# A change to a kernel

A Trainium2 kernel in raw Bass. Each change is traced through the code before it is run; then its result is given, and at the end why.

## The inputs

From the reference program:

~~~python
D_MODEL = 1024
BATCH = 1
SEQ = 512
DEPTH = 2
GRID_W = 64
Q_BLOCK = 128
NORM_EPS = 1e-6
ROPE_THETA = 10000.0
HY_D = 256
HY_ORDER = 2
HY_EMB = 33
HY_BANDS = (HY_EMB - 1) // 2
HY_FILTER_HIDDEN = 64
HY_DECAY_TARGET = 1e-2
HY_FAST_DECAY_PCT = 0.3
HY_SLOW_DECAY_PCT = 1.5
GQA_HEADS = 8
GQA_KV_HEADS = 2
GQA_HEAD_DIM = 64
MLA_HEADS = 4
MLA_Q_RANK = 256
MLA_KV_RANK = 128
MLA_NOPE_DIM = 64
MLA_ROPE_DIM = 32
MLA_V_DIM = 64
D_MIX = HY_D + GQA_HEADS * GQA_HEAD_DIM + MLA_HEADS * MLA_V_DIM
D_FF = 2816
IN_SPLITS = ((HY_ORDER + 1) * HY_D, GQA_HEADS * GQA_HEAD_DIM, GQA_KV_HEADS * GQA_HEAD_DIM,
             GQA_KV_HEADS * GQA_HEAD_DIM, MLA_Q_RANK, MLA_KV_RANK, MLA_ROPE_DIM)
D_IN = 1952
kernel_name = 'hybrid_hyena_gqa_mla_encoder'
F32 = jnp.float32
~~~

The reference program's inputs, by name, type and shape:

~~~text
x: float32 [1, 512, 1024]
mix_pre_norm: float32 [2, 1024]
w_in: float32 [2, 1024, 1952]
hy_conv_w: float32 [2, 3, 768]
hy_conv_b: float32 [2, 768]
hy_filt_w1: float32 [2, 33, 64]
hy_filt_b1: float32 [2, 64]
hy_filt_freq1: float32 [2, 64]
hy_filt_w2: float32 [2, 64, 64]
hy_filt_b2: float32 [2, 64]
hy_filt_freq2: float32 [2, 64]
hy_filt_w3: float32 [2, 64, 1024]
hy_skip: float32 [2, 2, 256]
gqa_q_norm: float32 [2, 64]
gqa_k_norm: float32 [2, 64]
mla_q_a_norm: float32 [2, 256]
mla_w_uq: float32 [2, 256, 384]
mla_kv_a_norm: float32 [2, 128]
mla_w_ukv: float32 [2, 128, 512]
hy_out_norm: float32 [2, 256]
gqa_out_norm: float32 [2, 512]
mla_out_norm: float32 [2, 256]
w_out: float32 [2, 1024, 1024]
mix_post_norm: float32 [2, 1024]
ffn_pre_norm: float32 [2, 1024]
w_up: float32 [2, 1024, 5632]
ffn_conv_w: float32 [2, 3, 5632]
ffn_conv_b: float32 [2, 5632]
w_down: float32 [2, 2816, 1024]
ffn_post_norm: float32 [2, 1024]
~~~

## The kernel

This version passes the check below. Parts that the changes do not touch are left out, as marked.

~~~python
from contextlib import ExitStack
import concourse.bass as bass
import numpy as np
from concourse import mybir
F32 = mybir.dt.float32
F32R = mybir.dt.float32r
ACT = mybir.ActivationFunctionType
ALU = mybir.AluOpType
AX = mybir.AxisListType
P = 128
DM, T, DEPTH = 1024, 512, 2
DC = DM // P
TC = T // P
GRID_W = 64
EPS = 1e-6
HD, HEMB, HHID = 256, 33, 64
GH, GKV, GD = 8, 2, 64
MH, MQR, MKVR, MN, MR, MV = 4, 256, 128, 64, 32, 64
MD = MN + MR
DFF = 2816
FC = DFF // P
D_IN = 3 * HD + GH * GD + 2 * GKV * GD + MQR + MKVR + MR
NF = T // 2
WIN = -(-D_IN // P)
# ... lines 25 to 31 left out
ITEM = 8
I_OUT = WIN
I_UP = I_OUT + DC
I_DOWN = I_UP + 2 * FC
DOWN_PARTS = [(0, FC % ITEM)] + [(k, ITEM) for k in range(FC % ITEM, FC, ITEM)]
ITEMS = I_DOWN + DC * len(DOWN_PARTS)
assert DEPTH == 2 and DEPTH * HHID == P
# ... lines 39 to 51 stand in the diff
def chunk(q, half, c):
    return 2 * (c + 1) if q == 0 else (2 * q + half) * DC + c + 1
PM = {}
_at = 0
for _name, _n in (("mix_pre", DC), ("hy_w", 18), ("hy_b", 6), ("skip", 4), ("mqa", 2), ("mkva", 1),
                  ("g_out", DC), ("mix_post", DC), ("ffn_pre", DC), ("ffn_post", DC), ("gq", 1), ("gk", 1)):
    PM[_name] = _at
    _at += _n
PM_A = _at
PM["ffn_w0"], PM["ffn_w1"], PM["ffn_w2"], PM["ffn_b"] = P, P + 2 * FC, 2 * P, 2 * P + 2 * FC
PM_ROWS = [PM_A, 4 * FC, 4 * FC]
PML = 3 * P
# ... lines 64 to 66 left out
class Chain:
    def __init__(self, eng, sem):
        self.eng, self.sem, self.n = eng, sem, 0
    def do(self, ins):
        ins.then_inc(self.sem, 1)
        self.n += 1
    def join(self):
        self.eng.wait_ge(self.sem, self.n)
def build(nc, a, out):
    ctx = ExitStack()
    with ctx:
# ... lines 78 to 81 left out
        xT = sb("xT", [P, DC, T])
# ... lines 83 to 85 left out
        ident = sb("ident", [P, P])
# ... lines 87 to 98 left out
        pm = sb("pm", [P, DEPTH * PML])
# ... lines 100 to 103 left out
        with ExitStack() as s:
            gh = sb("gh", [P, DC, T], F32R, s)
# ... lines 106 to 118 left out
        with ExitStack() as s:
            xio = sb("xio", [P, TC, DM], F32, s)
            pstage = sb("pstage", [P, 3 * DEPTH, P], F32, s)
# ... lines 122 to 125 left out
            fbf = sb("fbf", [P, 4], F32, s)
# ... lines 127 to 136 left out
        with ExitStack() as s:
            TF = sb("TF", [P, 2, 2, T], F32, s)
            TI = sb("TI", [P, 2, 4, NF], F32, s)
            KP = sb("KP", [P, 2, 2, T], F32, s)
            KM = sb("KM", [P, 2, 2, T], F32, s)
            with ExitStack() as s2:
                win = sb("win", [P, 2, 4, HD], F32, s2)
# ... lines 144 to 178 left out
        Q2 = [q2[:, 0, :], q2[:, 1, :], q2c[:]]
        KMLA = [ka[:, 0, :], kb[:, 0, :], ka[:, 1, :], kb[:, 1, :]]
        ysave = probT0
        groot = [rbc[:], cv[:, 1, :], rbc[:]]
# ... lines 183 to 191 stand in the diff
                "evac", "conv1", "conv_done", "nsq", "nstat", "nstd", "nrm", "nperm", "roped", "vtr", "vcopy", "khi", "klo",
                "fc_mm", "fc_done", "fd_mm", "fd_copy", "fd_done",
                "ha_mm", "hu_copy", "he_mm", "ho_mm", "he_copy", "h_prod", "hc_mm", "h_done",
                "q2hi", "q2lo", "m_hi", "n_tile", "nmax", "shift", "s_tile", "p_ready", "summed", "pv", "den_mm", "den_inv",
# ... lines 196 to 203 left out
        def one(w, lay):
            return w[bass.ds(lay, 1)]
        SQ_BANKS = [(2, 6), (0, 1)]
        STAT_BANK = [0, 2]
# ... lines 208 to 225 left out
        SCALE = MD ** -0.5
        @block.sync
        def _(sp):
            tok = a["x"].rearrange("b (c p) d -> p (b c) d", p=P)
            sp.dma_start(ident[:], a["c_ident"]).then_inc(S["ident_in"], 16)
            w_in = a["w_in"].rearrange("l (c p) n -> l p c n", p=P)
# ... lines 232 to 234 left out
            def item(lay, n, src, tiles=ITEM, cols=P):
                slot = item.slot
                item.slot = 1 - slot
                sp.wait_ge(S["lo_ready"], lay * ITEMS + n + 1)
                dst = raw[:, slot, :].rearrange("p (c n) -> p c n", n=P)[:, 0:tiles, 0:cols]
                sp.dma_start(dst, src.rearrange("o p c n -> (o p) c n")).then_inc(S[f"raw{slot}"], 16)
            item.slot = 0
            def swap_halves(lay, k):
                x = qf[:, k, :] if k < C_K - C_Q else cv[:, 0, :]
                sp.wait_ge(S["nrm"], lay * 7 + k + 1)
                if k >= 2:
                    sp.wait_ge(S["roped"], lay * 6 + k - 1)
                half = GD // 2
                for b in range(P // half):
                    o = b + 1 - 2 * (b % 2)
                    sp.dma_start(SWAP[k % 2][b * half:(b + 1) * half, :], x[o * half:(o + 1) * half, :]
                                 ).then_inc(S[f"sw_in{k % 2}"], 16)
            def x_quarter(i):
# ... lines 253 to 258 stand in the diff
                sp.dma_start(fst[i:i + 1, :], a[n].rearrange("(o l) n -> o (l n)", o=1)).then_inc(S["fconst_in"], 16)
            x_quarter(1)
            x_quarter(2)
            item(0, 0, w_in[0:1, :, :, 0:P])
            x_quarter(3)
            sp.wait_ge(S["const_ok"], 1)
# ... lines 265 to 273 stand in the diff
                    (PM["mix_post"], 0, a["mix_post_norm"]), (PM["ffn_pre"], 0, a["ffn_pre_norm"]),
                    (PM["ffn_post"], 0, a["ffn_post_norm"]),
                    (0, 1, a["ffn_conv_w"][:, 0, :]), (2 * FC, 1, a["ffn_conv_w"][:, 1, :]),
                    (0, 2, a["ffn_conv_w"][:, 2, :]), (2 * FC, 2, a["ffn_conv_b"])]
            for row, tile, v in rows:
                sp.dma_start(stage[row:row + v.shape[1] // P, tile, :, :],
                             v.rearrange("l (k p) -> k l p", p=P)).then_inc(S["par_in"], 16)
            for n, m in (("gqa_q_norm", "gq"), ("gqa_k_norm", "gk")):
# ... lines 282 to 307 stand in the diff
                        if i + j >= C_Q + 4:
                            swap_halves(lay, i + j - C_Q - 4)
                for i in range(WIN - 2, WIN):
                    w = min(P, D_IN - i * P)
                    item(lay, i, w_in[bass.ds(lay, 1), :, :, i * P:i * P + w], cols=w)
                    if i == C_K + 4:
                        swap_halves(lay, 4)
                sp.wait_ge(S["h_prod"], lay * 2 + 2)
                uq = a["mla_w_uq"][lay].rearrange("(c p) (h n) -> c p h n", p=P, h=MH)
                for c in range(2):
                    sp.dma_start(uqr[:, c, 0:MH * MN].rearrange("p (h n) -> p h n", h=MH), uq[c, :, :, 0:MN]
# ... lines 319 to 329 left out
                sp.wait_ge(S["evac"], lay * WIN + WIN)
                for half in range(2):
                    to, src = MN + half * MR // 2, MN + (1 - half) * MR // 2
                    sp.dma_start(krs[to:to + MR // 2, :], kr[src:src + MR // 2, :]).then_inc(S["kr_in"], 16)
                sp.wait_ge(S["q_roped"], lay + 1)
                for hh in range(MH):
                    for half in range(2):
                        to, src = MN + half * MR // 2, (half * MH + hh) * MR // 2
                        sp.dma_start(mqf[to:to + MR // 2, hh, :], qpe[src:src + MR // 2, :]).then_inc(S["mq_in"], 16)
                sp.wait_ge(S["roped"], lay * 6 + 6)
                for hh in range(MH):
                    sp.dma_start(mkf[MN:MD, hh, :], kr[MN:MD, :]).then_inc(S["mk_in"], 16)
# ... lines 342 to 358 left out
            for half in range(2):
                for c in range(0, DC, 2):
                    cols, at = slice(c * P, (c + 2) * P), slice(half * TC // 2, (half + 1) * TC // 2)
                    sp.wait_ge(S["o_copy"], half * DC + c + 2)
                    sp.dma_start(res[:, at, cols], xout[:, at, cols]).then_inc(S["out_sem"], 16)
            sp.wait_ge(S["out_sem"], 16 * DC)
        @block.gpsimd
        def _(pool):
            nc.gpsimd.memset(raw[:], 0.0).then_inc(S["raw_ok"], 1)
            pool.wait_ge(S["raw_ok"], 1)
            nc.gpsimd.tensor_scalar(ones_r[:], raw[:, 0, 0:P], 0.0, 1.0, ALU.mult, ALU.add).then_inc(S["lo_ready"], 2)
# ... lines 370 to 372 left out
            nc.gpsimd.memset(pad[:], 0.0).then_inc(S["const_ok"], 1)
            def lo(g, slot):
                pool.wait_ge(S["hi_ready"], g + 1)
                h, l = (xh[:], xl[:]) if third(0, g) else (wh[:, slot, :], wl[:, slot, :])
                nc.gpsimd.tensor_tensor(l, raw[:, slot, :], h.bitcast(F32), ALU.subtract).then_inc(S["lo_ready"], 1)
            def add(lay, b):
                last = (lay, b) == (DEPTH - 1, 1)
                for half in range(2):
                    for c in range(DC):
# ... lines 382 to 385 left out
                        nc.gpsimd.tensor_tensor(x, x, tb[:, c, HALF[half]], ALU.add).then_inc(S["x_new"], 1)
            lo(0, 0)
            lo(1, 1)
            pool.wait_ge(S["x_first"], DC)
            pool.sem_inc(S["x_new"], 2 * DC)
            for lay in range(DEPTH):
# ... lines 392 to 394 left out
                def q_lo(h):
                    half = h % 2
                    rows, other = slice(half * GD, (half + 1) * GD), slice((1 - half) * GD, (2 - half) * GD)
# ... lines 398 to 400 left out
                def shift(h):
# ... lines 402 to 404 left out
                    nc.gpsimd.tensor_tensor(diag[:, h % 2, :].rearrange("p (c n) -> p c n", c=TC),
                                            ident[:].unsqueeze(1).to_broadcast([P, TC, P]),
                                            nm[:, h % 2, :].unsqueeze(2).to_broadcast([P, TC, P]),
                                            ALU.mult).then_inc(S["shift"], 1)
                pool.wait_ge(S["lo_ready"], lay * ITEMS + I_OUT + 2)
# ... lines 410 to 435 left out
        def _(act):
            A = nc.scalar.activation
            def hi(lay, n, slot):
                act.wait_ge(S[f"raw{slot}"], lay * (8 * ITEMS) + n * 8 + (16 - 8 * slot))
                act.wait_ge(S["pe_item"], freed(lay, n))
                A(xh[:] if third(lay, n) else wh[:, slot, :], raw[:, slot, :], ACT.Copy).then_inc(S["hi_ready"], 1)
            C = Chain(act, S["act_self"])
            def inverse_root(dst, tmp, src, width, bias=True):
                if bias:
                    C.do(A(tmp, src, ACT.Ln, bias=eps[:, 0:1], scale=1.0 / width))
                else:
                    C.do(A(tmp, src, ACT.Ln))
                C.join()
                return A(dst, tmp, ACT.Exp, scale=-0.5 if bias else -1.0)
# ... lines 450 to 465 stand in the diff
                    A(ps[:, SQ_BANKS[q % 2][c % 2], :], xT[:, c, :], ACT.Square).then_inc(S["xsq"], 1)
            def prep_root(q):
                act.wait_ge(S["xstat"], q + 1)
                inverse_root(rbc[:], std[:], ps[:, SQ_BANKS[q % 2][0], :], DM).then_inc(S["rbc_ready"], 1)
            def ysquare(lay, b, m):
                if m >= 2:
                    act.wait_ge(S["ysq_used"], (lay * 2 + b) * (DC - 1) + m - 1)
                A(sq[:, m % 2, :], ps[:, m, :], ACT.Square).then_inc(S["ysq"], 1)
                if m < 4:
                    A(ysave[:, m, :], ps[:, m, :], ACT.Copy).then_inc(S["ycopy"], 1)
            def last_square(lay, b, half):
# ... lines 477 to 480 left out
                else:
                    act.wait_ge(S["pe_item"], lay * ITEMS + (I_UP if b == 0 else ITEMS) + 2)
                A(sq[:, m % 2, HALF[half]], ps[:, LAST_BANK[b][half], HALF[half]], ACT.Square).then_inc(S["ysq"], 1)
            def post(lay, b, half):
                act.wait_ge(S["stat_post"], (lay * 2 + b) * 2 + half + 1)
                inverse_root(rr[:, 0, HALF[half]], std[:, HALF[half]], ps[:, STAT_BANK[b], HALF[half]], DM
                             ).then_inc(S["rms_post"], 1)
            def new_stream(lay, b, n):
                q, off = lay * 2 + b + 1, (lay + b) * PML + PM["mix_pre" if b else "ffn_pre"]
# ... lines 490 to 492 left out
                prep(q, off, 0, range(4))
                post(lay, b, 1)
                prep(q, off, 0, range(4, DC))
                hi(lay, n, 0)
                prep(q, off, 1, range(DC))
                prep_squares(q, lay, n)
                prep_root(q)
# ... lines 500 to 523 stand in the diff
                    return pm[:, bass.ds(col + (PM[name] + i), 1)]
                def conv1(i):
                    act.wait_ge(S["evac"], lay * WIN + i + 1)
                    A(uc[:, i, :], pad[:, i % 2, 1:T + 1], ACT.Identity, scale=par("hy_w", 6 + i),
                      bias=par("hy_b", i)).then_inc(S["conv1"], 1)
                nsq_n = [0]
                def squares(i, src):
# ... lines 531 to 535 left out
                    A(sq[:, k % 2, :], src, ACT.Square).then_inc(S["nsq"], 1)
# ... lines 537 to 541 left out
                def khi():
                    act.wait_ge(S["roped"], lay * 6 + 5)
                    for kv in range(GKV):
                        rows = slice(kv * GD, (kv + 1) * GD)
                        for half in range(2):
                            A(ka[half * GD:(half + 1) * GD, kv, :], cv[rows, 0, :], ACT.Copy, scale=GD ** -0.5).then_inc(S["khi"], 1)
                def q_hi(h):
                    rows = slice((h % 2) * GD, (h % 2 + 1) * GD)
                    if h >= 3:
                        act.wait_ge(S["s_tile"], lay * N_TILES + TC * (h - 2))
                    A(Q2[h % 3][rows, :], qf[rows, h // 2, :], ACT.Copy).then_inc(S["q2hi"], 1)
                def filt_copy(k):
# ... lines 554 to 556 left out
                    A(yt[:, 0, :], ps[:, 4 + 2 * (k % 2), :], ACT.Copy).then_inc(S["fd_copy"], 1)
                def u_copy(o):
                    act.wait_ge(S["ha_mm"], lay * 2 + o + 1)
                    A(ut[:].rearrange("p (b c) d -> p b (c d)", b=2), ps[:, 4:6, :], ACT.Copy).then_inc(S["hu_copy"], 1)
# ... lines 561 to 570 stand in the diff
                    i = t - 1
                    if t == 11:
                        u_copy(1)
                    if 0 <= i < C_Q:
# ... lines 575 to 596 left out
                    if t == C_K + 4:
# ... lines 598 to 602 left out
                        for dst, src in ((uqh, uqr), (ukh, ukr)):
                            A(dst[:], src[:], ACT.Copy).then_inc(S["mhi"], 1)
                act.wait_ge(S["h_done"], lay * 2 + 2)
                act.wait_ge(S["nrm"], lay * 7 + 6)
                A(cqh[:], cq[:], ACT.Copy).then_inc(S["mhi"], 1)
                def group_square(k):
# ... lines 609 to 612 left out
                    A(sq[:, k % 2, :], src[:, k - c0, :], ACT.Square).then_inc(S["gsq"], 1)
# ... lines 614 to 619 left out
                def group_hi(g):
                    src, _, n, c0 = GROUPS[g]
                    for c in range(n):
                        act.wait_ge(S["y_norm"], lay * DC + c0 + c + 1)
                        A(yh[:, c0 + c, :], src[:, c, :], ACT.Copy).then_inc(S["ygh"], 1)
                def bank7(k):
                    kind, i = B7[k]
                    dst, scale = (mqf, 1.0) if kind == "n" else (mkf, SCALE)
                    act.wait_ge(S["b7_full"], lay * len(B7) + k + 1)
                    A(dst[0:MN, 2 * i, :], ps[0:MN, 7, :], ACT.Copy, scale=scale)
                    A(dst[0:MN, 2 * i + 1, :], ps[MN:2 * MN, 7, :], ACT.Copy, scale=scale).then_inc(S["b7_free"], 1)
                def mla_hi(i):
# ... lines 632 to 637 left out
                    A(KMLA[i][0:MD, :], mkf[0:MD, i, :], ACT.Copy).then_inc(S["m_hi"], 1)
                    A(Q2[h % 3][0:MD, :], mqf[0:MD, i, :], ACT.Copy).then_inc(S["m_hi"], 1)
                def exp(h, sc):
# ... lines 641 to 644 left out
                    A(probT[h % 4][:, sc, :], ps[:, S_BANK(h, sc), :], ACT.Exp).then_inc(S["p_ready"], 1)
# ... lines 646 to 651 left out
                act.wait_ge(S["pe_item"], lay * ITEMS + I_OUT + 2)
                for h in range(HEADS):
# ... lines 654 to 671 left out
                    if h == 1:
                        act.wait_ge(S["nrm"], lay * 7 + 7)
                        A(ckh[:], ckv[:], ACT.Copy).then_inc(S["mhi"], 1)
# ... lines 675 to 702 left out
                for m in range(DC - 1):
                    act.wait_ge(S["pe_item"], lay * ITEMS + I_OUT + m + 3)
# ... lines 705 to 710 left out
                for j in range(FC):
                    r = lay * FC + j
                    def tap(k):
                        act.wait_ge(S["f_evac"], r * 2 + k + 1)
                        A(cv[:, k, :], pad[:, k, 1:T + 1], ACT.Identity,
                          scale=pm[:, bass.ds(col + j + (PM["ffn_w1"] + k * FC), 1)],
                          bias=pm[:, bass.ds(col + j + (PM["ffn_b"] + k * FC), 1)]).then_inc(S["f_conv1"], 1)
# ... lines 718 to 722 left out
                    A(gact[:], cv[:, 0, :], ACT.Gelu_apprx_tanh).then_inc(S["f_gelu"], 1)
# ... lines 724 to 726 left out
                    A(fh[:, j:j + 1, :], fprod[:].rearrange("p (o t) -> p o t", o=1), ACT.Copy).then_inc(S["f_hi"], 1)
                tables("natural_log_exp_and_others")
                for m in range(DC):
# ... lines 730 to 733 left out
                    if m < DC - 1:
                        act.wait_ge(S["pe_item"], lay * ITEMS + I_DOWN + 3 * m + 2 + 3)
# ... lines 736 to 740 left out
            def turned(half, cs):
                for c in cs:
                    act.wait_ge(S["o_tr"], half * DC + c + 1)
                    A(xout[:, half * TC // 2:(half + 1) * TC // 2, c * P:(c + 1) * P],
                      ps[:, c % 2, 0:T // 2].rearrange("p (t n) -> p t n", t=TC // 2), ACT.Copy).then_inc(S["o_copy"], 1)
            last_square(DEPTH - 1, 1, 0)
            post(DEPTH - 1, 1, 0)
            last_square(DEPTH - 1, 1, 1)
            turned(0, range(2))
            post(DEPTH - 1, 1, 1)
            turned(0, range(2, DC))
            turned(1, range(DC))
        @block.tensor
        def _(pe):
# ... lines 755 to 761 stand in the diff
                if c % 2 == 0:
# ... lines 763 to 786 stand in the diff
            def stat_post(lay, b, half):
                bank, cols = STAT_BANK[b], HALF[half]
                if half == 0:
                    pe.wait_ge(S["ysq_used"], (lay * 2 + b + 1) * (DC - 1))
# ... lines 791 to 793 left out
                mm(ps[:, bank, cols], ones, acc[:, cols], start=True, stop=False)
                pe.wait_ge(S["ysq"], (lay * 2 + b) * (DC + 1) + DC + half)
                mm(ps[:, bank, cols], ones, sq[:, (DC - 1) % 2, cols], start=False, stop=True).then_inc(S["stat_post"], 1)
            def weights(lay, n):
                return (xh[:], xl[:]) if third(lay, n) else (wh[:, n % 2, :], wl[:, n % 2, :])
            def triple(lay, n, k, bank, cols, rh, rl, kx, start, stop):
# ... lines 800 to 804 left out
            def item_ready(lay, n):
                pe.wait_ge(S["hi_ready"], lay * ITEMS + n + 1)
                pe.wait_ge(S["lo_ready"], lay * ITEMS + n + 3)
            def last_item(lay, b, n, tile_n, rh, rl, k0, start):
                item_ready(lay, n)
                for half in range(2):
# ... lines 811 to 815 left out
                    ins.then_inc(S["pe_item" if half else "y_half"], 1)
                stat_post(lay, b, 1)
            def tiles(lay, n, slot, bank, tile_n, rh, rl, k0, start, stop, cols=P, gate=None, ks=None):
                g = lay * ITEMS + n
                pe.wait_ge(S["hi_ready"], g + 1)
                pe.wait_ge(S["lo_ready"], g + 3)
                for k in ks or range(tile_n):
                    if gate:
                        gate(k)
                    w_hi, w_lo = (w[:, k * P:k * P + cols] for w in weights(lay, n))
                    x_hi, x_lo = rh[:, k0 + k, :], rl[:, k0 + k, :]
                    mm(ps[0:cols, bank, :], w_hi, x_hi, start=start and k == 0, stop=False)
                    mm(ps[0:cols, bank, :], w_hi, x_lo, start=False, stop=False)
                    ins = mm(ps[0:cols, bank, :], w_lo, x_hi, start=False, stop=stop and k == tile_n - 1)
# ... lines 830 to 837 stand in the diff
                    for k in range(DC + lag):
                        if k < DC:
                            pe.wait_ge(S["gh_ready"], chunk(q, half, k))
                            pe.wait_ge(S["gl_ready"], chunk(q, half, k))
# ... lines 842 to 847 stand in the diff
            for lay in range(DEPTH):
                def item(t):
                    if 3 <= t < WIN - 2:
                        pe.wait_ge(S["evac"], lay * WIN + (t - 2 if t < 5 else t - 1))
                    cols = min(P, D_IN - t * P)
                    def gate(k):
                        if t == 2 and k == (6 if lay else 4):
                            x_stat(lay * 2)
                        if t == WIN - 1 and k in (2, 3):
                            peaks(0, [k])
                    tiles(lay, t, t % 2, W_BANK[t], DC, gh, gl, 0, True, True, cols, gate)
                def filt_taps(j):
                    par_, c = divmod(j, 2)
                    if j == 0:
                        pe.wait_ge(S["filt_in"], lay * 16 + 16)
                        pe.wait_ge(S["w3_in"], 16 * 2 * DEPTH)
                    if j >= 2:
                        pe.wait_ge(S["fc_done"], lay * 4 + j - 1)
                    b = 4 + 2 * (j % 2)
                    rows = slice(lay * HHID, (lay + 1) * HHID)
                    w = w3[rows, :].rearrange("k (o d n) -> k d o n", o=2, d=2)
                    t0 = 2 * P * c + par_
                    for d in range(2):
                        lo = t0 + 1 - d
                        ins = mm(ps[:, b + d, :].rearrange("p (o n) -> p o n", o=2), h2[rows, lo:lo + 2 * P - 1:2], w[:, d, :, :],
                                 start=True, stop=True)
                    ins.then_inc(S["fc_mm"], 1)
                def filt_spec(k):
                    b = 4 + 2 * (k % 2)
                    if k == 0:
                        pe.wait_ge(S["tab_in"], lay * 32 + 32)
# ... lines 879 to 920 left out
                def stat(k, chunks, weights, first_sq):
                    pe.wait_ge(S["nsq"], lay * 8 + first_sq + len(chunks))
                    pe.wait_ge(S["const_in"], 16 * 2)
# ... lines 924 to 928 left out
                def peaks(h, tiles_):
                    for qc in tiles_:
                        cols = slice(qc * P, (qc + 1) * P)
# ... lines 932 to 947 left out
                        mm(ps[:, N_BANK(h, qc), :], q, k, start=True, stop=True).then_inc(S["n_tile"], 1)
                def scores(h, sc):
# ... lines 950 to 960 left out
                    keys = slice(sc * P, (sc + 1) * P)
                    if h < GH:
                        mm(ps[:, bank, :], ka[:, h // 4, keys], Q2[h % 3], start=True, stop=False)
                        mm(ps[:, bank, :], kb[:, h // 4, keys], Q2[h % 3], start=False, stop=False)
                    else:
                        mm(ps[:, bank, :], mkf[0:MD, h - GH, keys], mqf[0:MD, h - GH, :], start=True, stop=False)
                    if sc == 0:
# ... lines 968 to 975 stand in the diff
                        filt_spec(3)
                    if t == 6:
                        h_turn(0)
# ... lines 979 to 983 left out
                        h_forward(1)
                    if t == 14:
                        h_inverse(1)
# ... lines 987 to 992 stand in the diff
                        filt_taps(2)
                        filt_taps(3)
                    if t == 4:
# ... lines 996 to 1023 left out
                def group(g):
# ... lines 1025 to 1027 left out
                    mm(ps[:, 7, :], ones, acc[:], start=True, stop=True).then_inc(S["gstat"], 1)
                def bank7(k):
# ... lines 1030 to 1047 left out
                    else:
                        cols = slice(i * P, (i + 1) * P)
# ... lines 1050 to 1144 left out
                for m in range(DC):
                    if m == 2:
                        pe.wait_ge(S["f_evac"], lay * 2 * FC + 2 * FC)
                    for i, (k0, n) in enumerate(DOWN_PARTS):
# ... lines 1149 to 1158 left out
                        else:
# ... lines 1160 to 1165 left out
                            ins.then_inc(S["pe_item"], 1)
            for half in range(2):
                for c in range(DC):
                    if c % 2:
                        pe.wait_ge(S["x_new"], 4 * DEPTH * DC + (half * DC + c + 1) // 2)
# ... lines 1171 to 1180 left out
        def _(dve):
            V = Chain(dve, dve_self)
            tt, ts, stt = nc.vector.tensor_tensor, nc.vector.tensor_scalar, nc.vector.scalar_tensor_tensor
            copy = nc.vector.tensor_copy
            def operand_lo(q, off, c, half=0):
                cols = HALF[half] if q else slice(0, T)
                dve.wait_ge(S["gh_ready"], chunk(q, half, c))
                stt(out=gl[:, c, cols], in0=xT[:, c, cols], scalar=pm[:, bass.ds(off + c, 1)], in1=gh[:, c, cols].bitcast(F32),
                    op0=ALU.mult, op1=ALU.subtract).then_inc(S["gl_ready"], 1 if q else 2)
            def ysum(lay, b, m):
# ... lines 1191 to 1193 left out
                else:
                    dve.wait_ge(S["ysq_used"], (lay * 2 + b) * (DC - 1) + m)
                    tt(acc[:], acc[:], sq[:, m % 2, :], ALU.add).then_inc(S["ysq_used"], 1)
            def xsum(q):
                for c in range(DC):
                    dve.wait_ge(S["xsq"], q * DC + c + 1)
                    x2 = ps[:, SQ_BANKS[q % 2][c % 2], :]
                    if c == 0:
                        copy(acc[:], x2).then_inc(S["xsq_used"], 1)
                    else:
                        dve.wait_ge(S["xsq_used"], q * DC + c)
                        tt(acc[:], acc[:], x2, ALU.add).then_inc(S["xsq_used"], 1)
            def step(lay, b, c, half):
                cols = HALF[half]
# ... lines 1208 to 1212 left out
                stt(out=tb[:, c, cols], in0=y, scalar=pm[:, bass.ds(gain, 1)], in1=rr[:, 0, cols],
                    op0=ALU.mult, op1=ALU.mult).then_inc(S["t_ready"], 1)
            def own_add(lay, b, c, half, done):
                dve.wait_ge(S["t_ready"], ((lay * 2 + b) * 2 + half) * DC + c + 1)
                x = xT[:, c, HALF[half]]
                tt(x, x, tb[:, c, HALF[half]], ALU.add).then_inc(S[done], 1)
            def new_stream(lay, b):
                q, off = lay * 2 + b + 1, (lay + b) * PML + PM["mix_pre" if b else "ffn_pre"]
                for half in range(2):
                    dve.wait_ge(S["rms_post"], (lay * 2 + b) * 2 + half + 1)
                    for c in range(DC + 2):
                        if c < DC:
                            step(lay, b, c, half)
                            if c == half == 0:
                                own_add(lay, b, 0, 0, "x_new")
                        if c >= 2:
                            operand_lo(q, off, c - 2, half)
# ... lines 1230 to 1232 left out
                    for c in range(0, DC, 2):
                        step(lay, 1, c, half)
                        step(lay, 1, c + 1, half)
                        own_add(lay, 1, c, half, "x_own")
# ... lines 1237 to 1243 stand in the diff
                V.do(ts(n, n, -MAGIC, None, ALU.add))
                V.join()
                for part in PI2:
                    V.do(stt(out=x, in0=n, scalar=-part, in1=x, op0=ALU.mult, op1=ALU.add))
                    V.join()
                ts(x, x, PI, -PI, ALU.min, ALU.max).then_inc(S["f_arg"], 1)
# ... lines 1250 to 1261 stand in the diff
                    return pm[rows, bass.ds(col + (PM[name] + i), 1)]
                def evac(t, dst, rows=P):
                    dve.wait_ge(S["pe_item"], lay * ITEMS + t + 3)
                    if 2 <= t < C_Q:
                        dve.wait_ge(S["conv_done"], lay * 6 + t - 1)
                    if t == C_MKR:
                        stt(out=dst, in0=ps[0:rows, W_BANK[t], :], scalar=SCALE, in1=rbc[0:rows, :], op0=ALU.mult,
                            op1=ALU.mult).then_inc(S["evac"], 1)
                    else:
                        tt(dst, ps[0:rows, W_BANK[t], :], rbc[0:rows, :], ALU.mult).then_inc(S["evac"], 1)
                def conv(i):
# ... lines 1273 to 1276 left out
                    stt(out=u, in0=pad[:, i % 2, 2:T + 2], scalar=par("hy_w", 12 + i), in1=u, op0=ALU.mult,
                        op1=ALU.add).then_inc(S["conv_done"], 1)
                def taps(j):
                    dve.wait_ge(S["fc_mm"], lay * 4 + j + 1)
                    if j:
                        dve.wait_ge(S["fc_done"], lay * 4 + j)
                    b = 4 + 2 * (j % 2)
                    for d in range(2):
                        w = win[:, d, j, :].unsqueeze(1).to_broadcast([P, 2, HD])
                        V.do(tt(yt[:, d, :].rearrange("p (o n) -> p o n", o=2),
                                ps[:, b + d, :].rearrange("p (o n) -> p o n", o=2), w, ALU.mult))
                    V.join()
                    V.do(tt(hsum[:, j, :], yt[:, 0, :], yt[:, 1, :], ALU.add))
                    tt(hdif[:, j, :], yt[:, 0, :], yt[:, 1, :], ALU.subtract).then_inc(S["fc_done"], 1)
                    V.join()
# ... lines 1292 to 1320 left out
                def h_gate(o):
# ... lines 1322 to 1330 left out
                    tt(uc[:, 1, :], uc[:, 1, :], uc[:, 3 + 2 * o, :], ALU.mult).then_inc(S["h_done"], 1)
# ... lines 1332 to 1342 left out
                def rotate(k, x):
                    dve.wait_ge(S[f"sw_in{k % 2}"], (lay * (3 - k % 2) + k // 2 + 1) * 64)
                    dve.wait_ge(S["const_in"], 16 * 2)
# ... lines 1346 to 1350 left out
                    tt(x, yt[:, 0, :], yt[:, 1, :], ALU.add).then_inc(S["roped"], 1)
                def klo():
                    for kv in range(GKV):
                        rows = slice(kv * GD, (kv + 1) * GD)
                        for half in range(2):
                            dve.wait_ge(S["khi"], lay * 4 + 2 * kv + 2)
                            stt(out=kb[half * GD:(half + 1) * GD, kv, :], in0=cv[rows, 0, :], scalar=GD ** -0.5,
                                in1=ka[rows, kv, :].bitcast(F32), op0=ALU.mult, op1=ALU.subtract).then_inc(S["klo"], 1)
# ... lines 1359 to 1369 left out
                def row_sums(h):
                    dve.wait_ge(S["p_ready"], lay * N_TILES + (h + 1) * TC)
                    if h >= 2:
# ... lines 1373 to 1383 stand in the diff
                        spectrum(2)
                        spectrum(3)
                    if t == 10:
# ... lines 1387 to 1407 left out
                    elif t == C_MKV:
                        evac(t, ckv[:])
                    elif t == C_MKR:
# ... lines 1411 to 1416 stand in the diff
                        taps(3)
                    if 0 <= t - 1 < C_Q:
                        conv(t - 1)
# ... lines 1420 to 1442 left out
                def group_sum(k):
# ... lines 1444 to 1449 left out
                    else:
                        dve.wait_ge(S["gsq_used"], lay * DC + k)
                        tt(acc[:], acc[:], sq[:, k % 2, :], ALU.add).then_inc(S["gsq_used"], 1)
                def group_norm(g):
                    src, _, n, c0 = GROUPS[g]
                    dve.wait_ge(S["gstd"], lay * 3 + g + 1)
                    for c in range(n):
                        stt(out=src[:, c, :], in0=src[:, c, :], scalar=par("g_out", c0 + c), in1=groot[g], op0=ALU.mult,
                            op1=ALU.mult).then_inc(S["y_norm"], 1)
# ... lines 1459 to 1463 left out
                def rotate_kr():
                    rows = slice(MN, MD)
# ... lines 1466 to 1469 left out
                    tt(kr[rows, :], yt[rows, 0, :], yt[rows, 1, :], ALU.add).then_inc(S["roped"], 1)
                    V.join()
                def bank7(k):
# ... lines 1473 to 1475 left out
                    if kind == "pe":
# ... lines 1477 to 1481 left out
                        tt(qpe[:], yt[:, 0, :], yt[:, 1, :], ALU.add).then_inc(S["q_roped"], 1)
# ... lines 1483 to 1485 left out
                def pair_out(p):
# ... lines 1487 to 1491 left out
                    tt(dst, ps[:, 5 + p % 2, :], rr[:, p % 2, :], ALU.mult).then_inc(S["y_pair"], 1)
# ... lines 1493 to 1545 left out
                for j in range(FC):
                    r = lay * FC + j
                    def f_evac(k):
                        dve.wait_ge(S["pe_item"], lay * ITEMS + j * 2 + (I_UP + k + 3))
# ... lines 1550 to 1575 left out
def constants():
# ... lines 1577 to 1579 left out
    rows, cols = np.divmod(np.arange(T), GRID_W)
# ... lines 1581 to 1603 left out
    lo, hi = np.log(1e-2) / 1.5, np.log(1e-2) / 0.3
# ... lines 1605 to 1608 left out
    c["c_win"] = np.ascontiguousarray(np.stack([tiles(window), tiles(late)], 1))
# ... lines 1610 to 1636 left out
~~~

## The check

Each version is built for the chip and then run in the instruction-level simulator with its race detector on. The run must end, and the outputs must be finite and agree with the reference within bounds. A version can fail by a data race, a semaphore race, a deadlock, NaN or inf, wrong values, a read of memory that it has not written, or a refusal by the build. The simulator fills memory that was never written with NaN and refuses most reads of bytes that still belong to an earlier tile.

## Change 1, to the kernel above

~~~diff
--- before.py
+++ after.py
@@ -39,13 +39,13 @@
 assert I_OUT % 2 == 0 and I_UP % 2 == 0 and I_DOWN % 2 == 0 and ITEMS % 2 == 0
 def third(lay, n):
     lay, n = lay + n // ITEMS, n % ITEMS
-    return n in (I_OUT + DC - 1, I_UP + 2, ITEMS - 1) or (n == 2 and lay > 0)
+    return n in (2, I_OUT + DC - 1, I_UP + 2, ITEMS - 1)
 def freed(lay, n):
     lay, n = lay + n // ITEMS, n % ITEMS
     g = lay * ITEMS + n
-    if n in (I_OUT + DC - 1, ITEMS - 1, I_UP + 1, I_UP + 4) or (lay > 0 and n in (1, 4)):
+    if n in (I_OUT + DC - 1, ITEMS - 1, I_UP + 1, I_UP + 4, 4) or (lay > 0 and n == 1):
         return g - 1
-    if n == I_UP + 2 or (lay > 0 and n == 2):
+    if n in (2, I_UP + 2):
         return g
     return g + 1
 HALF = [slice(0, T // 2), slice(T // 2, T)]
@@ -183,9 +183,9 @@
         ps = ctx.enter_context(nc.psum_tensor("ps", [P, 8, T], F32))
         S = {}
         for name in (
-                "ident_in", "fconst_in", "fw2_in", "const_in", "x_in0", "x_in1", "x_in2", "x_in3", "par_in", "w3_in",
+                "ident_in", "fconst_in", "fw2_in", "const_in", "x_in0", "x_in1", "x_in2", "x_in3", "pre_in", "par_in", "w3_in",
                 "filt_in", "tab_in", "mla_in", "raw0", "raw1", "sw_in0", "sw_in1", "kr_in", "mk_in", "mq_in", "out_sem",
-                "raw_ok", "const_ok", "x_tr", "x_first", "fst_tr", "par_tr", "par_ok", "f_mm", "f_arg", "f_sin",
+                "raw_ok", "const_ok", "x_tr", "x_first", "fst_tr", "pre_tr", "pre_ok", "par_tr", "par_ok", "f_mm", "f_arg", "f_sin",
                 "hi_ready", "lo_ready", "pe_item",
                 "x_new", "gh_ready", "gl_ready", "xsq", "xsq_used", "xstat", "rbc_ready",
                 "y_half", "x_own", "ysq", "ysq_used", "ycopy", "stat_post", "rms_post", "t_ready",
@@ -253,6 +253,9 @@
                 cols = slice(i * DM // 4, (i + 1) * DM // 4)
                 sp.dma_start(xio[:, :, cols], tok[:, :, cols]).then_inc(S[f"x_in{i}"], 16)
             x_quarter(0)
+            stage = pstage[:].rearrange("p (l t) n -> p t l n", t=3)
+            sp.dma_start(stage[PM["mix_pre"]:PM["mix_pre"] + DC, 0, :, :],
+                         a["mix_pre_norm"].rearrange("l (k p) -> k l p", p=P)).then_inc(S["pre_in"], 16)
             sp.dma_start(zT[:], a["c_z"]).then_inc(S["fconst_in"], 16)
             sp.dma_start(fw1[:], a["hy_filt_w1"].rearrange("l k n -> k l n")).then_inc(S["fconst_in"], 16)
             for i, n in enumerate(("hy_filt_b1", "hy_filt_freq1", "hy_filt_b2", "hy_filt_freq2")):
@@ -265,9 +268,9 @@
             for l in range(DEPTH):
                 at = slice(l * HHID, (l + 1) * HHID)
                 sp.dma_start(fw2[at, at], a["hy_filt_w2"][l]).then_inc(S["fw2_in"], 16)
-            stage = pstage[:].rearrange("p (l t) n -> p t l n", t=3)
+            item(0, 1, w_in[0:1, :, :, P:2 * P])
             g0 = PM["g_out"]
-            rows = [(PM["mix_pre"], 0, a["mix_pre_norm"]), (PM["hy_w"], 0, a["hy_conv_w"].rearrange("l k n -> l (k n)")),
+            rows = [(PM["hy_w"], 0, a["hy_conv_w"].rearrange("l k n -> l (k n)")),
                     (PM["hy_b"], 0, a["hy_conv_b"]), (PM["skip"], 0, a["hy_skip"].rearrange("l k n -> l (k n)")),
                     (PM["mqa"], 0, a["mla_q_a_norm"]), (PM["mkva"], 0, a["mla_kv_a_norm"]),
                     (g0, 0, a["hy_out_norm"]), (g0 + 2, 0, a["gqa_out_norm"]), (g0 + 6, 0, a["mla_out_norm"]),
@@ -282,26 +285,25 @@
                 for half in range(2):
                     sp.dma_start(stage[PM[m]:PM[m] + 1, 0, :, half * GD:(half + 1) * GD],
                                  a[n].rearrange("(o l) n -> o l n", o=1)).then_inc(S["par_in"], 16)
-            item(0, 1, w_in[0:1, :, :, P:2 * P])
             for l in range(DEPTH):
                 for lo in range(0, 4 * HD, T):
                     sp.dma_start(w3[l * HHID:(l + 1) * HHID, lo:lo + T], a["hy_filt_w3"][l][:, lo:lo + T]
                                  ).then_inc(S["w3_in"], 16)
+            item(0, 2, w_in[0:1, :, :, 2 * P:3 * P])
+            sp.dma_start(win[:], a["c_win"]).then_inc(S["filt_in"], 16)
+            item(0, 3, w_in[0:1, :, :, 3 * P:4 * P])
+            sp.dma_start(TF[:], a["c_tf"]).then_inc(S["tab_in"], 16)
             for dst, src in ((b64, "c_b64"), (rope, "c_rope")):
                 sp.dma_start(dst[:], a[src]).then_inc(S["const_in"], 16)
-            sp.wait_ge(S["par_ok"], 3 * DEPTH)
-            sp.wait_ge(S["f_sin"], 2)
+            sp.dma_start(TI[:], a["c_ti"]).then_inc(S["tab_in"], 16)
             for lay in range(DEPTH):
                 if lay:
                     item(lay, 2, w_in[lay:lay + 1, :, :, 2 * P:3 * P])
                     sp.wait_ge(S["rms_post"], 4 * lay)
-                else:
-                    sp.wait_ge(S["x_new"], 2 * DC)
-                sp.dma_start(win[:], a["c_win"]).then_inc(S["filt_in"], 16)
-                for i in range(3 if lay else 2, 4):
-                    item(lay, i, w_in[bass.ds(lay, 1), :, :, i * P:(i + 1) * P])
-                sp.dma_start(TF[:], a["c_tf"]).then_inc(S["tab_in"], 16)
-                sp.dma_start(TI[:], a["c_ti"]).then_inc(S["tab_in"], 16)
+                    sp.dma_start(win[:], a["c_win"]).then_inc(S["filt_in"], 16)
+                    item(lay, 3, w_in[lay:lay + 1, :, :, 3 * P:4 * P])
+                    sp.dma_start(TF[:], a["c_tf"]).then_inc(S["tab_in"], 16)
+                    sp.dma_start(TI[:], a["c_ti"]).then_inc(S["tab_in"], 16)
                 for i in range(4, WIN - 3, 2):
                     for j in range(2):
                         item(lay, i + j, w_in[bass.ds(lay, 1), :, :, bass.ds((i + j) * P, P)])
@@ -450,16 +452,14 @@
             def tables(name):
                 nc.scalar.preload_act_table_set(name)
             def prep(q, off, half, cs):
-                cols = HALF[half] if q else slice(0, T)
+                cols = HALF[half]
                 for c in cs:
                     act.wait_ge(S["x_new"], chunk(q, half, c))
                     A(gh[:, c, cols], xT[:, c, cols], ACT.Copy, scale=pm[:, bass.ds(off + c, 1)]
-                      ).then_inc(S["gh_ready"], 1 if q else 2)
+                      ).then_inc(S["gh_ready"], 1)
             def prep_squares(q, lay, n):
                 for c in range(DC):
-                    if c == 1 and q == 0:
-                        hi(lay, n, 0)
-                    if c == (4 if q else DC - 1):
+                    if c == 4:
                         hi(lay, n + 1, 1)
                     if c >= 2:
                         act.wait_ge(S["xsq_used"], q * DC + c - 1)
@@ -500,24 +500,46 @@
             def sines(k):
                 act.wait_ge(S["f_arg"], k + 1)
                 A(h1[:] if k == 0 else h2[:, 1:T + 1], arg[:, 0, :], ACT.Sin).then_inc(S["f_sin"], 1)
-            for c in range(DC):
+            def x_copy(c):
                 act.wait_ge(S["x_tr"], c + 1)
                 A(xT[:, c, :], ps[:, c % 4, :], ACT.Copy).then_inc(S["x_first"], 1)
-                if c == 5:
-                    sines(0)
-            act.wait_ge(S["pe_item"], 2)
-            hi(0, 0, 0)
+            def x_scale(c):
+                A(gh[:, c, :], ps[:, c % 4, :], ACT.Copy, scale=pm[:, PM["mix_pre"] + c:PM["mix_pre"] + c + 1]
+                  ).then_inc(S["gh_ready"], 2)
+            x_copy(0)
+            act.wait_ge(S["pre_tr"], 1)
+            A(pm[:, PM["mix_pre"]:PM["mix_pre"] + DC], ps[:, 4, 0:DC], ACT.Copy).then_inc(S["pre_ok"], 1)
+            x_copy(1)
+            act.wait_ge(S["pre_ok"], 1)
+            x_scale(0)
+            x_scale(1)
+            for c in range(2, DC):
+                x_copy(c)
+                x_scale(c)
+                if c == 4:
+                    hi(0, 0, 0)
+                if c == 6:
+                    hi(0, 1, 1)
+            sines(0)
+            for c in range(DC):
+                if c >= 2:
+                    act.wait_ge(S["xsq_used"], c - 1)
+                else:
+                    act.wait_ge(S["x_first"], DC)
+                A(ps[:, SQ_BANKS[0][c % 2], :], xT[:, c, :], ACT.Square).then_inc(S["xsq"], 1)
+                if c == 3:
+                    hi(0, 2, 0)
             for i in range(3 * DEPTH):
                 act.wait_ge(S["par_tr"], i + 1)
-                n = PM_ROWS[i % 3]
-                A(pm[:, i * P:i * P + n], ps[:, 4 + i % 2, 0:n], ACT.Copy).then_inc(S["par_ok"], 1)
+                first, n = DC if i == 0 else 0, PM_ROWS[i % 3]
+                A(pm[:, i * P + first:i * P + n], ps[:, 4 + i // 3, i % 3 * P + first:i % 3 * P + n], ACT.Copy
+                  ).then_inc(S["par_ok"], 1)
+            hi(0, 3, 1)
             act.wait_ge(S["const_ok"], 1)
             sines(1)
             tables("natural_log_exp_and_others")
-            act.wait_ge(S["x_first"], DC)
+            prep_root(0)
             act.wait_ge(S["par_ok"], 3 * DEPTH)
-            act.wait_ge(S["const_ok"], 1)
-            hi(0, 1, 1)
             for lay in range(DEPTH):
                 col = lay * PML
                 def par(name, i=0):
@@ -561,10 +583,6 @@
                 def e_copy(o):
                     act.wait_ge(S["he_mm"], lay * 2 + o + 1)
                     A(ebuf[:], ps[:, 6:8, :], ACT.Copy).then_inc(S["he_copy"], 1)
-                if lay == 0:
-                    prep(0, PM["mix_pre"], 0, range(DC))
-                    prep_squares(0, 0, 2)
-                    prep_root(0)
                 for t in range(WIN):
                     if t >= 3:
                         hi(lay, t + 1, (t + 1) % 2)
@@ -755,7 +773,7 @@
             mm = nc.tensor.matmul
             def filt_layer(k):
                 w, x = (fw1[:].rearrange("k l n -> k (l n)"), zT[:]) if k == 0 else (fw2[:], h1[:])
-                mm(ps[:, 6, :], w, x, start=True, stop=True).then_inc(S["f_mm"], 1)
+                mm(ps[:, 7, :], w, x, start=True, stop=True).then_inc(S["f_mm"], 1)
             pe.sem_inc(S["pe_item"], 2)
             pe.wait_ge(S["ident_in"], 16)
             for c in range(DC):
@@ -763,24 +781,23 @@
                     pe.wait_ge(S[f"x_in{c // 2}"], 16)
                 if c >= 4:
                     pe.wait_ge(S["x_first"], c - 3)
+                    pe.wait_ge(S["gh_ready"], chunk(0, 0, c - 4))
                 for t in range(TC):
                     ins = nc.tensor.transpose(ps[:, c % 4, t * P:(t + 1) * P], xio[:, t, c * P:(c + 1) * P], ident[:])
                 ins.then_inc(S["x_tr"], 1)
                 if c == 1:
+                    pe.wait_ge(S["pre_in"], 16)
+                    nc.tensor.transpose(ps[:, 4, 0:DC], pstage[0:DC, 0, :], ident[0:DC, 0:DC]).then_inc(S["pre_tr"], 1)
                     pe.wait_ge(S["fconst_in"], 16 * 6)
                     nc.tensor.transpose(ps[:, 5, 0:4], fst[:], ident[0:4, 0:4]).then_inc(S["fst_tr"], 1)
                     filt_layer(0)
-            pe.wait_ge(S["fw2_in"], 16 * DEPTH)
-            pe.wait_ge(S["f_sin"], 1)
-            filt_layer(1)
-            pe.wait_ge(S["par_in"], 16 * 20)
-            for i in range(3 * DEPTH):
-                n = PM_ROWS[i % 3]
-                if i >= 2:
-                    pe.wait_ge(S["par_ok"], i - 1)
-                nc.tensor.transpose(ps[:, 4 + i % 2, 0:n], pstage[0:n, i, :], ident[0:n, 0:n]).then_inc(S["par_tr"], 1)
-            pe.wait_ge(S["f_sin"], 2)
-            pe.wait_ge(S["const_ok"], 1)
+            def parameters():
+                pe.wait_ge(S["par_in"], 16 * 19)
+                pe.wait_ge(S["pre_ok"], 1)
+                for i in range(3 * DEPTH):
+                    n = PM_ROWS[i % 3]
+                    nc.tensor.transpose(ps[:, 4 + i // 3, i % 3 * P:i % 3 * P + n], pstage[0:n, i, :], ident[0:n, 0:n]
+                                        ).then_inc(S["par_tr"], 1)
             def x_stat(q):
                 pe.wait_ge(S["xsq_used"], q * DC + DC)
                 mm(ps[:, SQ_BANKS[q % 2][0], :], ones, acc[:], start=True, stop=True).then_inc(S["xstat"], 1)
@@ -830,8 +847,7 @@
                 if ks is None or ks[-1] == tile_n - 1:
                     ins.then_inc(S["pe_item"], 1)
             def first_pair(lay, q, n, banks):
-                for slot in range(2):
-                    item_ready(lay, n + slot)
+                item_ready(lay, n)
                 lag = 1 if q else LAG
                 for half in range(2 if q else 1):
                     cols = HALF[half] if q else slice(0, T)
@@ -842,6 +858,12 @@
                             first = triple(lay, n, k, banks[0], cols, gh, gl, k, k == 0, k == DC - 1)
                             if k == DC - 1 and (half or not q):
                                 first.then_inc(S["pe_item"], 1)
+                        if k == DC - 2 and q == 0:
+                            pe.wait_ge(S["fw2_in"], 16 * DEPTH)
+                            pe.wait_ge(S["f_sin"], 1)
+                            filt_layer(1)
+                        if k == lag:
+                            item_ready(lay, n + 1)
                         if k >= lag:
                             second = triple(lay, n + 1, k - lag, banks[1], cols, gh, gl, k - lag, k == lag, k == DC + lag - 1)
                 second.then_inc(S["pe_item"], 1)
@@ -968,8 +990,10 @@
                         pe.wait_ge(S["shift"], lay * HEADS + h + 1)
                     mm(ps[:, bank, :], ones_r[:], diag[:, h % 2, :], start=False, stop=True).then_inc(S["s_tile"], 1)
                 first_pair(lay, lay * 2, 0, (0, 1))
+                if lay == 0:
+                    parameters()
                 for t in range(2, WIN):
-                    if t == 2:
+                    if t == 2 and lay:
                         filt_taps(0)
                     if t == 5:
                         filt_spec(2)
@@ -987,6 +1011,10 @@
                     if t == WIN - 1:
                         peaks(0, [0, 1])
                     item(t)
+                    if t == 2 and lay == 0:
+                        pe.wait_ge(S["par_ok"], 3 * DEPTH)
+                        pe.wait_ge(S["f_sin"], 2)
+                        filt_taps(0)
                     if t == 2:
                         filt_taps(1)
                     if t == 3:
@@ -1237,7 +1265,7 @@
             def sine_arg(k):
                 dve.wait_ge(S["f_mm"], k + 1)
                 x, n = arg[:, 0, :], arg[:, 1, :]
-                V.do(ts(x, ps[:, 6, :], fbf[:, 2 * k:2 * k + 1], fbf[:, 2 * k + 1:2 * k + 2], ALU.add, ALU.mult))
+                V.do(ts(x, ps[:, 7, :], fbf[:, 2 * k:2 * k + 1], fbf[:, 2 * k + 1:2 * k + 2], ALU.add, ALU.mult))
                 V.join()
                 V.do(ts(n, x, 1.0 / (2 * np.pi), MAGIC, ALU.mult, ALU.add))
                 V.join()
@@ -1250,12 +1278,13 @@
             dve.wait_ge(S["fst_tr"], 1)
             V.do(copy(fbf[:], ps[:, 5, 0:4]))
             V.join()
-            for k in range(2):
-                sine_arg(k)
-            dve.wait_ge(S["x_first"], DC)
-            dve.wait_ge(S["par_ok"], 3 * DEPTH)
-            dve.wait_ge(S["const_ok"], 1)
-            dve.wait_ge(S["f_sin"], 2)
+            sine_arg(0)
+            for c in range(DC):
+                dve.wait_ge(S["x_first"], c + 1)
+                operand_lo(0, PM["mix_pre"], c)
+            xsum(0)
+            dve.wait_ge(S["f_sin"], 1)
+            sine_arg(1)
             for lay in range(DEPTH):
                 col = lay * PML
                 def par(name, i=0, rows=slice(0, P)):
@@ -1373,11 +1402,9 @@
                         dve.wait_ge(S["den_mm"], lay * PAIRS + h // 2)
                     pT = probT[h % 4]
                     tt(tsum[:, h % 2, :, :], pT[:, 0:2, :], pT[:, 2:4, :], ALU.add).then_inc(S["summed"], 1)
-                if lay == 0:
-                    for c in range(DC):
-                        operand_lo(0, PM["mix_pre"], c)
-                xsum(lay * 2)
-                taps(0)
+                if lay:
+                    xsum(lay * 2)
+                    taps(0)
                 dve.wait_ge(S["rbc_ready"], lay * 2 + 1)
                 for t in range(WIN):
                     if t == 5:
@@ -1411,6 +1438,9 @@
                         V.join()
                         evac(t, kr[MN:MD, :], MR)
                     if t == 1:
+                        if lay == 0:
+                            dve.wait_ge(S["const_ok"], 1)
+                            taps(0)
                         taps(1)
                     if t == 3:
                         taps(2)
~~~

### Trace

1. Hunks in order.
 - `third`/`freed`: item 2 of layer 0 moves to `xh`/`xl`; thresholds for n = 2 and 4 change.
 - Semaphores `pre_in`, `pre_tr`, `pre_ok` are added.
 - SP: `mix_pre` is loaded early into `pstage`, and item(0,1) moves before the parameter rows. Items 2 and 3, `win`, `TF` and `TI` of layer 0 go out without the waits on `par_ok`, `f_sin`, `x_new`.
 - ACT: `x_scale` writes `gh` from banks 0 to 3. Squares go to banks 2/6, parameter copies read banks 4/5, and `prep_root(0)` moves.
 - PE: `filt_layer` goes to bank 7 and the second call moves into `first_pair`. `parameters()` puts three transposes in bank 4 and three in bank 5. `filt_taps(0)` moves after item(2).
 - DVE: bank 7, early `operand_lo` and `xsum(0)`, later `taps(0)`.

2. Does `freed` protect the weight buffers? `pe_item` starts at 2, and item n brings it to n+3. n=2 in layer 0 uses `xh` for the first time, so threshold 2 is enough. In layer 1 the previous `xh` user is g-3, done at value g. n=4 uses `wh` slot 0, last read by item 0, done at 3 = g-1. n=3 keeps g+1 = 4, which is item 1 done. All agree.

3. Can the start deadlock? PE at c=1 waits `pre_in` 16 and `fconst_in` 96; SP issues both before any blocking wait. ACT does `x_copy(0)`, waits `pre_tr` 1, writes `pm`, does `x_copy(1)`, then `x_scale(0)`. PE at c=4 needs `x_first` 1 and `gh_ready` 2, both supplied. At c=7 it needs `x_first` 4 and `gh_ready` 8. SP item(0,2) waits `lo_ready` 3, met by lo(0) after `hi(0,0,0)` at c=4. item(0,3) waits 4, met by lo(1) after `hi(0,1,1)` at c=6. PE in `first_pair` at k=6 needs `f_sin` 1, which ACT gives from `f_arg` 1. ACT's `par_tr` follows `first_pair`, and `prep_root(0)` waits for x_stat inside item(2), whose operand `hi(0,2,0)` is issued before. No cycle.

4. Counts: one of 20 parameter DMAs moved to `pre_in`, so 16*19 is consistent. `gh_ready` still gains 2 per chunk, total 16. `tab_in` still reaches 32 for layer 0.

5. Do the PE's first products overwrite banks still read by ACT? Bank 0 is last read by `x_scale(4)`; `item_ready(0,0)` needs `hi(0,0,0)`, later on ACT's strict FIFO. Bank 1 is last read by `x_scale(5)`; `item_ready(lay, n + 1)` precedes the first `triple` into it and needs `hi(0,1,1)` after c=6. Both close.

6. Banks 2, 6, 7. Squares in bank 2 follow `x_scale(6)` on ACT behind the wait for `x_first` 8, which needs `x_copy(7)`, issued after `x_scale(6)`, and `x_stat(0)` waits `xsq_used` 8 before PE writes there. `filt_layer(1)` in bank 7 waits `f_sin` 1, which follows DVE's use of that bank through `f_arg`. `filt_taps(1)` comes after `f_sin` 2 and after x_stat. Also closed. `arg` is rewritten only after `dve.wait_ge(S["f_sin"], 1)`.

7. `pm`: columns 0 to 7 are written before `pre_ok`, and `operand_lo` reads them after `gh_ready`. The i=0 copy starts at `first = DC`, so it does not touch them. Layer 1's rows come from the early DMA, which covers both layers.

8. Banks 4 and 5 in `parameters()`. PE waits `par_in` and `pre_ok` once, then issues `nc.tensor.transpose(ps[:, 4 + i // 3, i % 3 * P:...])` for i = 0..5 with no wait between them. ACT does `act.wait_ge(S["par_tr"], i + 1)` and copies from bank `4 + i // 3`. For i=0, ACT reads bank 4 columns 8 up to `PM_ROWS[0]` once `par_tr` is 1. At that point PE may write bank 4 columns 128 on for i=1. Does anything hold PE? The loop's old `par_ok` wait is gone, and the next `par_ok` wait stands after item(2). Does anything hold ACT until `par_tr` 3? No, only i+1. The bytes are disjoint, but the Trainium skill's PSUM page says a TensorE write and a ScalarE read of one bank × quadrant collide even at disjoint columns, and asks for a guard by bank. The old alternation `4 + i % 2` with `par_ok >= i - 1` kept the engines in different banks. The same overlap exists for i=1/2 in bank 4 and for i=3/4 and 4/5 in bank 5. This is an unordered pair.

9. Early table loads. `xio` and `pstage` live in one `with ExitStack() as s:`, and `TF`, `TI`, `KP`, `KM`, `win` in the next at the same indent. `TF` and `TI` take 8192 bytes each per partition, `xio` 16384. Lines 127 to 136 are left out, so whether something permanent sits between them is not shown. The removed waits (`par_ok`, `f_sin`, `x_new` at 2*DC) fit a reuse of that space. If it is reused, is the `TF` DMA after the last `xio` read? The SP wait before it is `lo_ready` 4, which implies `hi(0,1,1)`, hence `x_tr` 7 only. The c=7 transposes read `xio[:, t, 896:1024]` and are not implied. The DMA could then overwrite them: a race too, conditional on the layout. Placement of `gh` against `xio` rests on left-out lines as well.

10. Constants: PE's wait for `const_ok` is gone, but `filt_taps(0)` waits `f_sin` 2, and ACT waits `const_ok` before `sines(1)`. DVE's layer body starts after `rbc_ready`, later on ACT than that wait. Closed.

11. Weighing: counts, weight buffers and banks 0 to 3, 6 and 7 hold. The fault met first, if the layout reuses space, is the `TF` load against the last `xio` transposes. The fault visible without layout is the unguarded sharing of banks 4 and 5 between PE's transposes and ACT's copies. Both are of one kind, so the forecast is a data race. The remaining doubt is whether the detector flags disjoint columns of one bank and where `TF` really lies.

Verdict before the run: it fails with a data race (chance of passing: 30 in 100).

### Result

The version failed with a data race.

~~~text
PsumBankConflict: PSUM bank conflict (core 0): Activation READ(ps) and the earlier PE WRITE(ps) both use PSUM bank 4, partitions 0-31, and nothing orders them: the earlier instruction is PE instruction #87 and engine Activation is only synchronized with PE instructions through #85.
Prior Instruction I-3325 :  PE Matmult out=[dt.float32@ps_set+2304:[[4096, 128], [1, 88]]] in=[dt.float32@ident_set:[[128, 88], [1, 88]], dt.float32@pstage_set+256:[[768, 88], [1, 128]]] start_tensor_calc=True stop_tensor_calc=True is_transpose=True tile_size=(128, 128) tile_position=(0, 0)  update:S[par_tr]++1
Current Instruction I-1264 : ACT Activation wait:S[par_tr]>=1 out=[dt.float32@pm_set+8:[[768, 128], [1, 65]]] in=[dt.float32@ps_set+2056:[[4096, 128], [1, 65]], 0, 1, 0] func=ActivationFunctionType.Copy  update:S[par_ok]++1
~~~

## Trying a fix

Step 8 found it: PE #87 (ps+2304, pstage+256) is transpose i=2 in bank 4; `par_tr` >= 1 orders Activation's i=0 copy only through #85. ACT must wait for each bank's third transpose, 3 or 6; this keeps the layout and covers bank 5.

~~~diff
--- before.py
+++ after.py
@@ -531,5 +531,5 @@
                     hi(0, 2, 0)
             for i in range(3 * DEPTH):
-                act.wait_ge(S["par_tr"], i + 1)
+                act.wait_ge(S["par_tr"], 3 * (i // 3 + 1))
                 first, n = DC if i == 0 else 0, PM_ROWS[i % 3]
                 A(pm[:, i * P + first:i * P + n], ps[:, 4 + i // 3, i % 3 * P + first:i % 3 * P + n], ACT.Copy
~~~

At count 3 PE has left bank 4, at 6 bank 5, and `filt_taps(0)` waits for all six copies. PE waits for no copy inside `parameters()`, so no cycle arises and no count changes. The TF load against the last `xio` reads stays a risk if they share space; it was probably issued before the reported copy without complaint, so passing is more likely than not. Chance of passing: 76 in 100.

The patched version passed the check.

The run confirms the cure: the race detector accepts both banks with ACT's copies held to counts 3 and 6, though the patched version was not run on a chip. The line gives up only the overlap of a bank's first copies with its later transposes, which was the fault itself. It also shows no race at the early `TF` load. The forecast's view that this load was probably issued before the reported copy stays a guess, since no message shows that order; whether the load shares bytes with `xio` rests on left-out lines. The forecast was also too broad in saying that PE waits for no copy inside `parameters()`: it waits for `pre_ok`, which ACT's copy of the `mix_pre` columns raises. That copy stands before the changed wait on ACT, so there is still no cycle. No further printed place needs the same mend.

## Why change 1 failed

The Trainium skill's PSUM page gives the deciding rule: a TensorE write and a ScalarE read of one bank × quadrant collide even on disjoint columns. Overlapping on a chip, they raise `PSUM_COLLISION` (status 1004) and the read mostly returns wrong data. Before the change, `4 + i % 2` with `pe.wait_ge(S["par_ok"], i - 1)` let PE refill a bank only after its last copy.

The trace in hindsight. Step 8 decided it: PE unguarded over the bank, ACT waiting for `i + 1` only, a collision despite disjoint columns. It named the i = 1 transpose against the first copy; the run reported i = 2, a member of the same unguarded group. Step 9 was a conditional doubt resting on left-out lines: `TF` loaded over `xio` with only `x_tr` 7 implied. The patched version keeps those early loads unchanged and passes, so the simulator finds no such race there. That settles step 11's ranking of this load as met first, and its other doubt too: the detector does flag disjoint columns of one bank.

To carry over. When a change packs several PE transposes or matmuls into one PSUM bank and drops the wait between them, check that every read is ordered against every write to that bank in the partition quadrants it reads, not only against the write of its own columns: the reading engine waits for the last of those writes, or PE waits for the read before it writes there again.
